# A change to a kernel

A Trainium2 kernel in Tile. Each change is traced through the code before it is run; then its result is given, and at the end why.

## The inputs

From the reference program:

~~~python
D_MODEL = 1024
BATCH = 1
SEQ = 1024
DEPTH = 1
CHUNK = 64
Q_BLOCK = 128
A_HEADS = 8
A_HEAD_DIM = 64
A_WIDTH = A_HEADS * A_HEAD_DIM
KV_LATENT = 128
IDX_HEADS = 8
IDX_DIM = 64
TOPK_MAX = 256
B_HEADS = 8
B_HEAD_DIM = 64
B_WIDTH = B_HEADS * B_HEAD_DIM
W_LORA = 64
A_LORA = 64
G_LORA = 128
D_FF = 4 * D_MODEL
RMS_EPS = 1e-6
GN_EPS = 64e-5
N_IN_A = A_WIDTH + KV_LATENT + IDX_HEADS * IDX_DIM + IDX_DIM + IDX_HEADS
N_IN_B = 3 * B_WIDTH + W_LORA + A_LORA + G_LORA
N_IN = N_IN_A + N_IN_B
MIX_WIDTH = A_WIDTH + B_WIDTH
kernel_name = 'hybrid_dsa_rwkv7_adaln_block'
_first_inputs = setup_inputs
~~~

The reference program's inputs, by name, type and shape:

~~~text
x: float32 [1, 1024, 1024]
c: float32 [1, 1024]
w_ada: float32 [1, 1024, 6144]
b_ada: float32 [1, 6144]
g_mix: float32 [1, 1024]
g_ffn: float32 [1, 1024]
w_in: float32 [1, 1024, 3016]
g_q: float32 [1, 64]
g_k: float32 [1, 64]
g_kv: float32 [1, 128]
w_uk: float32 [1, 128, 8, 64]
w_uv: float32 [1, 128, 8, 64]
mu_shift: float32 [1, 1792]
w0: float32 [1, 512]
w2: float32 [1, 64, 512]
a0: float32 [1, 512]
a2: float32 [1, 64, 512]
g2: float32 [1, 128, 512]
k_k: float32 [1, 512]
k_a: float32 [1, 512]
r_k: float32 [1, 8, 64]
ln_w: float32 [1, 512]
ln_b: float32 [1, 512]
w_out: float32 [1, 1024, 1024]
w_ff1: float32 [1, 1024, 4096]
w_ff2: float32 [1, 4096, 1024]
~~~

## The kernel

This version passes the check below. Parts that the changes do not touch are left out, as marked.

~~~python
import concourse.bass as bass
import concourse.tile as tile
from concourse import mybir
F32 = mybir.dt.float32
F32R = mybir.dt.float32r
BF16 = mybir.dt.bfloat16
I32 = mybir.dt.int32
AF = mybir.ActivationFunctionType
ALU = mybir.AluOpType
AX = mybir.AxisListType
PSUM = bass.MemoryType.PSUM
S = 1024
D = 1024
HALF = 512
FF = 4096
TOPK = 256
NEG = -1.0e30
EM05 = 0.6065306597126334
RMS_EPS = 1e-6
GN_EPS = 64e-5
LB = 1
XB = 1
OFF_B = 1224
C_Q, C_LAT, C_QI, C_KI = 0, 512, 640, 1152
PC = {}
# ... lines 26 to 30 left out
NPC = _n
CC = {}
_n = 0
for _name, _w in (("ident", 128), ("oblk", 128), ("tri", 128), ("zmask", 128), ("yinit", 256), ("ind", 32), ("sel", 128),
                  ("dmat", 128), ("cdiag", 128)):
    CC[_name] = (_n, _w)
    _n += _w
NCC = _n
def make_consts():
    import numpy as np
    c = np.zeros((128, NCC), np.float32)
    def put(name, a):
        o, w = CC[name]
        c[:, o:o + w] = a
    p = np.arange(128)
    put("ident", np.eye(128))
    put("oblk", (p[:, None] // 64 == p[None, :] // 64))
    same = p[:, None] // 64 == p[None, :] // 64
# ... lines 49 to 71 left out
MARKS, MK = [], [None]
def body(tc, I, out, dbg=None):
    nc = tc.nc
    V, G, A, T = nc.vector, nc.gpsimd, nc.scalar, nc.tensor
    from contextlib import ExitStack
    ctx = ExitStack()
    def mmul(out, lhsT, rhs, start=True, stop=True, **kw):
        r = T.matmul(out, lhsT, rhs, start=start, stop=stop, **kw)
        if MK[0]:
            MARKS.append((MK[0], int(r.ins.name.split("-")[1])))
            MK[0] = None
        return r
    def mark(n):
        MK[0] = n
    cst = ctx.enter_context(tc.tile_pool(name="cst", bufs=1))
    per = ctx.enter_context(tc.tile_pool(name="per", bufs=1))
    wp = ctx.enter_context(tc.tile_pool(name="wp", bufs=2))
    hp = ctx.enter_context(tc.tile_pool(name="hp", bufs=1))
    dp_cm = tc.tile_pool(name="dp", bufs=1)
    dp = dp_cm.__enter__()
    pm = ctx.enter_context(tc.tile_pool(name="pm", bufs=1, space=PSUM))
    BANKS = dict(mm=2, dx=1, f=2, c=2, o=1)
    def pst(tag):
        return pm.tile([128, 512], F32, name="ps_" + tag, tag=tag, bufs=BANKS[tag])
    con = cst.tile([128, NCC], F32, name="con")
    prm = cst.tile([128, NPC], F32, name="prm")
    nc.sync.dma_start(prm, I["prm"])
    nc.sync.dma_start(con, I["con"])
    def C(name, a=0, b=None):
        o, w = CC[name]
        return con[:, o + a:o + (w if b is None else b)]
    def P(name, a=0, b=None):
        o, w = PC[name]
        return prm[:, o + a:o + (w if b is None else b)]
    ident = C("ident")
    ones128 = cst.tile([128, 128], F32, name="ones128")
    V.memset(ones128, 1.0)
    epsr = cst.tile([128, 1], F32, name="epsr")
    V.memset(epsr, RMS_EPS)
    epsg = cst.tile([128, 1], F32, name="epsg")
    V.memset(epsg, GN_EPS)
    dmat = cst.tile([128, 128], BF16, name="dmat")
    V.tensor_copy(dmat, C("dmat"))
    nsl = cst.tile([128, 8, 128], BF16, name="nsl")
    for h in range(8):
        G.tensor_scalar(nsl[:, h, :], ident, -2.0 * 2.0 ** -(h + 1), 1.0, ALU.mult, ALU.mult)
    omu = cst.tile([128, 14], F32, name="omu")
    V.tensor_scalar(omu, P("mu"), -1.0, 1.0, ALU.mult, ALU.add)
    oka = cst.tile([128, 4], F32, name="oka")
    V.tensor_scalar(oka, P("k_a"), -1.0, 1.0, ALU.mult, ALU.add)
    gqk = cst.tile([128, 1], F32, name="gqk")
    V.tensor_tensor(gqk, P("g_q"), P("g_k"), ALU.mult)
    V.tensor_scalar(gqk, gqk, 0.125, None, ALU.mult)
    w2a = cst.tile([65, 512], F32, name="w2a")
    nc.sync.dma_start(w2a[0:64], I["w2"])
    nc.sync.dma_start(w2a[64:65], I["w0"])
    a2w = cst.tile([128, 512], F32, name="a2w")
    nc.sync.dma_start(a2w[64:128], I["a2"])
    g2w = cst.tile([128, 512], F32, name="g2w")
    nc.sync.dma_start(g2w, I["g2"])
    mod = per.tile([128, 48], F32, name="mod")
    lastp = per.tile([128, 2, 14], F32, name="lastp")
    V.memset(lastp[:, 0, :], 0.0)
    Hst = [per.tile([128, 2, 64], F32, name=f"H{j}") for j in range(4)]
    for j in range(4):
        V.memset(Hst[j], 0.0)
    wn = [per.tile([128, 4, 8], F32, name=f"wn{i}") for i in range(2)]
    mixd = tc.dram_tile([8, 128, S], F32, name="mixd")
    khd = tc.dram_tile([4, 128, S], F32, name="khd")
    qhd = tc.dram_tile([2, 4, 128, HALF], F32, name="qhd")
    rkvd = tc.dram_tile([12, 128, S], F32, name="rkvd")
    xwd = tc.dram_tile([128, S], F32, name="xwd")
    sgd = tc.dram_tile([128, S], F32, name="sgd")
    rnd = tc.dram_tile([8, S], F32, name="rnd")
    ssd = tc.dram_tile([8, S], F32, name="ssd")
    qid = tc.dram_tile([4, 128, S], F32, name="qid")
    kid = tc.dram_tile([64, S], F32, name="kid")
    vd = tc.dram_tile([S, 512], F32, name="vd")
    csil = cst.tile([128, 8, 32], F32, name="csil")
    V.memset(csil, 0.0)
    A.activation(csil[:, :, 0], P("c"), AF.Silu)
    g1 = per.tile([128, 16], F32, name="g1")
    def modulation(j, rp, bufs):
        mark('mod')
        pc = pst("dx")
        for nb in range(8):
            raw = rp.tile([128, 8, 128], F32, name="wraw", tag="wraw", bufs=bufs)
            col = j * 1024 + nb * 128
            nc.sync.dma_start(raw, I["w_ada"][:, col:col + 128].rearrange("(k p) n -> p k n", p=128))
            ps = pst("mm")
            for k in range(8):
                g = k % 4
                mmul(ps[32 * g:32 * g + 32, 0:128], csil[:, k, :], raw[:, k, :], start=(k < 4), stop=(k >= 4),
                     tile_position=(0, 32 * g))
            row = wp.tile([128, 128], F32, name="mrow", tag="mrow", bufs=2)
            A.copy(row, ps[:, 0:128])
            mmul(pc[:, nb:nb + 1], row, ones128[:, 0:1])
        V.tensor_tensor(mod[:, 8 * j:8 * j + 8], pc[:, 0:8], P("b_ada", 8 * j, 8 * j + 8), ALU.add)
    def mod_scale(n):
        sc = mod[:, 8:16] if n == 0 else mod[:, 32:40]
        gg = P("g_mix") if n == 0 else P("g_ffn")
        V.scalar_tensor_tensor(g1[:, 8 * n:8 * n + 8], sc, 1.0, gg, ALU.add, ALU.mult)
    def h_tiles(hp=hp):
        hh = hp.tile([128, 8, HALF], F32R, name="hh", tag="hh", bufs=1)
        hl = hp.tile([128, 8, HALF], F32R, name="hl", tag="hl", bufs=1)
        return hh, hl
    def norm_in(hf, xp, nb, tag):
        mark('norm%d' % hf)
        hh, hl = h_tiles()
        for tt in range(4):
            xin = xp.tile([128, D], F32, name="xin", tag="xin", bufs=nb)
            nc.sync.dma_start(xin, I["x"][hf * HALF + tt * 128:hf * HALF + tt * 128 + 128, :])
            jk = dp.tile([128, D], BF16, name="njk", tag="shy", bufs=2)
            ss = dp.tile([128, 2], F32, name="nss", tag="nss", bufs=2)
            A.activation(jk, xin, AF.Square, accum_out=ss[:, 0:1])
            A.activation(ss[:, 1:2], ss[:, 0:1], AF.Sqrt, scale=1.0 / D, bias=epsr)
            V.reciprocal(ss[:, 1:2], ss[:, 1:2])
            V.tensor_scalar(xin, xin, ss[:, 1:2], None, ALU.mult)
            for kk in range(2):
                ps = pst(tag)
                for k in range(4):
                    T.transpose(ps[:, k * 128:(k + 1) * 128], xin[:, (kk * 4 + k) * 128:(kk * 4 + k + 1) * 128], ident)
                v = xp.tile([128, 4, 128], F32, name="nv", tag="nv", bufs=nb)
                for k in range(4):
                    kx = kk * 4 + k
                    V.tensor_scalar(v[:, k, :], ps[:, k * 128:k * 128 + 128], g1[:, kx:kx + 1], mod[:, kx:kx + 1],
                                    ALU.mult, ALU.add)
                dst = (slice(None), slice(kk * 4, kk * 4 + 4), slice(tt * 128, tt * 128 + 128))
                A.copy(hh[dst], v)
                G.tensor_tensor(hl[dst], v, hh[dst].bitcast(F32), ALU.subtract)
        return hh, hl
    def load_xT(hf, xp):
        xT = xp.tile([128, 8, HALF], F32, name="xT", tag="xT", bufs=1)
        for tt in range(4):
            xin = xp.tile([128, D], F32, name="xin2", tag="xin2", bufs=XB)
            nc.sync.dma_start(xin, I["x"][hf * HALF + tt * 128:hf * HALF + tt * 128 + 128, :])
            for kk in range(2):
                ps = pst("dx")
                for k in range(4):
                    T.transpose(ps[:, k * 128:(k + 1) * 128], xin[:, (kk * 4 + k) * 128:(kk * 4 + k + 1) * 128], ident)
                A.copy(xT[:, kk * 4:kk * 4 + 4, tt * 128:tt * 128 + 128], ps.rearrange("p (k t) -> p k t", k=4))
        return xT
    def norm_T(xT, n, xp, hp):
        ps = pst("dx")
        for k in range(8):
            sq = xp.tile([128, HALF], F32, name="sq", tag="s2", bufs=3)
            A.activation(sq, xT[:, k, :], AF.Square)
            g = k % 4
            mmul(ps[32 * g:32 * g + 32, :], ones128[:, 0:32], sq, start=(k < 4), stop=(k >= 4),
                 tile_position=(0, 32 * g))
        part = xp.tile([128, HALF], F32, name="part", tag="s2", bufs=3)
        A.copy(part, ps)
        ps2 = pst("dx")
        mmul(ps2, C("sel"), part)
        rn = xp.tile([128, HALF], F32, name="rn", tag="rn", bufs=1)
        A.activation(rn, ps2, AF.Sqrt, scale=1.0 / D, bias=epsr)
        V.reciprocal(rn, rn)
        hh, hl = h_tiles(hp)
        for k in range(8):
            v = xp.tile([128, HALF], F32, name="hv", tag="s2", bufs=3)
            V.tensor_tensor(v, xT[:, k, :], rn, ALU.mult)
            V.tensor_scalar(v, v, g1[:, 8 * n + k:8 * n + k + 1], mod[:, 24 * n + k:24 * n + k + 1], ALU.mult, ALU.add)
            A.copy(hh[:, k, :], v)
            V.tensor_tensor(hl[:, k, :], v, hh[:, k, :].bitcast(F32), ALU.subtract)
        return hh, hl
    def load_w(w, row0, nk, col0, M):
        raw = wp.tile([128, 8, 128], F32, name="wraw", tag="wraw", bufs=2)
        nc.sync.dma_start(raw[:, 0:nk, 0:M],
                          w[row0:row0 + nk * 128, col0:col0 + M].rearrange("(k p) n -> p k n", p=128))
        hi = wp.tile([128, 8, 128], F32R, name="whi", tag="whi", bufs=2)
        lo = wp.tile([128, 8, 128], F32R, name="wlo", tag="wlo", bufs=2)
        A.copy(hi[:, 0:nk, 0:M], raw[:, 0:nk, 0:M])
        G.tensor_tensor(lo[:, 0:nk, 0:M], raw[:, 0:nk, 0:M], hi[:, 0:nk, 0:M].bitcast(F32), ALU.subtract)
        return hi, lo
    def dense(w, row0, nk, col0, M, rh, rl):
        hi, lo = load_w(w, row0, nk, col0, M)
        ps = pst("mm")
        for k in range(nk):
            mmul(ps[0:M], hi[:, k, 0:M], rh(k), start=(k == 0), stop=False)
            mmul(ps[0:M], hi[:, k, 0:M], rl(k), start=False, stop=False)
            mmul(ps[0:M], lo[:, k, 0:M], rh(k), start=False, stop=(k == nk - 1))
        return ps
    def proj(hf, hT, col0, M):
        return dense(I["w_in"], 0, 8, col0, M, lambda k: hT[0][:, k, :], lambda k: hT[1][:, k, :])
    def shifted(hf, hT, mi, col0, dst=None):
        ps = proj(hf, hT, OFF_B + col0, 128)
        t1 = dp.tile([128, HALF], F32, name="sh1", tag="sh1", bufs=2)
        A.activation(t1, ps, AF.Identity, scale=omu[:, mi:mi + 1])
        y = dst if dst is not None else dp.tile([128, HALF], F32, name="shy", tag="shy", bufs=2)
        mu = P("mu", mi, mi + 1)
        V.scalar_tensor_tensor(y[:, 1:HALF], ps[:, 0:HALF - 1], mu, t1[:, 1:HALF], ALU.mult, ALU.add)
        V.scalar_tensor_tensor(y[:, 0:1], lastp[:, hf, mi:mi + 1], mu, t1[:, 0:1], ALU.mult, ALU.add)
        if hf == 0:
            A.copy(lastp[:, 1, mi:mi + 1], ps[:, HALF - 1:HALF])
        return y
    def stat(ps, src, j):
        mmul(ps[0:8, :], C("ind", 8 * j, 8 * j + 8), src, start=(j == 0), stop=(j == 3))
    def inverse(ps, sl, floor, scale, bias):
        st = dp.tile([8, HALF], F32, name="stt", tag="fsq", bufs=2)
        A.copy(st, ps[0:8, :])
        nc.sync.dma_start(ssd[:, sl], st)
        r = dp.tile([128, 32], F32, name="sti", tag="sti", bufs=2)
        nc.sync.dma_start(r, ssd[:, sl].rearrange("r (q n) -> r q n", n=32))
        A.activation(r, r, AF.Sqrt, scale=scale, bias=bias)
        if floor:
            V.tensor_scalar(r, r, floor, None, ALU.max)
        V.reciprocal(r, r)
        nc.sync.dma_start(rnd[:, sl].rearrange("r (q n) -> r q n", n=32), r)
    def spread(dst, j, sl):
        for h in range(2):
            nc.sync.dma_start(dst[h * 64:h * 64 + 64], rnd[2 * j + h:2 * j + h + 1, sl].to_broadcast([64, HALF]))
    def rwkv_proj(hf, hT):
        mark('bproj%d' % hf)
        sl = slice(hf * HALF, hf * HALF + HALF)
        pss = pst("dx")
        for i, nm in ((1, "k"), (0, "r"), (2, "v")):
            if i == 0:
                y = shifted(hf, hT, 0, 1536)
                A.activation(y[0:64], y[0:64], AF.Tanh)
                nc.sync.dma_start(xwd[:, sl], y)
                y = shifted(hf, hT, 1, 1664)
                A.activation(y, y, AF.Sigmoid)
                nc.sync.dma_start(sgd[:, sl], y)
            for j in range(4):
                y = shifted(hf, hT, 2 + i * 4 + j, i * 512 + j * 128)
                nc.sync.dma_start(rkvd[i * 4 + j, :, sl], y)
                if i == 1:
                    sq = dp.tile([128, HALF], F32, name="fsq", tag="fsq", bufs=2)
                    A.activation(sq, y, AF.Square, scale=P("k_k", j, j + 1))
                    stat(pss, sq, j)
            if i == 1:
                inverse(pss, sl, 1e-12, 1.0, 0.0)
    def c3(x):
        return x.rearrange("p (c t) -> p c t", t=64)
    def flat(x):
        return x.rearrange("p a b -> p (a b)")
    def rwkv_feat(hf, j, L4, bd, gp, rp):
        mark('feat%d%d' % (hf, j))
        tw, xa, sg = L4
        sl = slice(hf * HALF, hf * HALF + HALF)
        def tmp(nm, tag=None, bufs=1):
            return rp.tile([128, HALF], F32, name=nm, tag=tag or nm, bufs=bufs)
        rT, kT = tmp("rT"), tmp("kT")
        v2 = rp.tile([128, 8, 2, 64], F32, name="v2", tag="v2", bufs=1)
        nc.sync.dma_start(kT, rkvd[4 + j, :, sl])
        nc.sync.dma_start(rT, rkvd[j, :, sl])
        for d in range(2):
            nc.sync.dma_start(v2[:, :, d, :], c3(rkvd[8 + j, :, sl]))
        KR, Lb = (gp.tile([128, 8, 2, 64], F32, name=n, tag=n, bufs=2) for n in ("KR", "Lb"))
        WC = gp.tile([128, 8], F32, name="WC", tag="WC", bufs=2)
        bvs = gp.tile([128, HALF], F32, name="bvs", tag="bvs", bufs=3)
        sig = rp.tile([128, 4, 128], F32, name="sig", tag="sig", bufs=1)
        ps = pst("f")
        for tt in range(4):
            mmul(ps[:, tt * 128:tt * 128 + 128], tw[:, tt * 128:tt * 128 + 128], w2a[:, j * 128:j * 128 + 128])
        A.activation(sig, ps.rearrange("p (a b) -> p a b", a=4), AF.Sigmoid)
        prn = tmp("prn")
        spread(prn, j, sl)
        kap = tmp("kap")
        V.scalar_tensor_tensor(kap, kT, P("k_k", j, j + 1), prn, ALU.mult, ALU.mult)
        pa = pst("f")
        mmul(pa, a2w[64:128, j * 128:j * 128 + 128], xa[64:128, :])
        aT = tmp("aT")
        A.activation(aT, pa, AF.Sigmoid, bias=P("a0", j, j + 1))
        kp = tmp("kp")
        A.activation(kp, aT, AF.Identity, scale=P("k_a", j, j + 1), bias=oka[:, j:j + 1])
        G.tensor_tensor(kp, kp, kT, ALU.mult)
        bT = aT
        G.tensor_tensor(bT, kap, aT, ALU.mult)
        rk = tmp("rk", "Bh")
        V.scalar_tensor_tensor(rk, rT, P("r_k", j, j + 1), kp, ALU.mult, ALU.mult)
        pb = pst("f")
        mmul(pb, C("oblk"), rk)
        V.tensor_tensor(c3(bvs), c3(pb), v2[:, :, 0, :], ALU.mult)
        pw = pst("f")
        for tt in range(4):
            mmul(pw[:, tt * 128:tt * 128 + 128], sig[:, tt, :], C("tri"))
        wi, wr = tmp("wincl"), tmp("wrec", bufs=2)
        A.activation(wi, pw, AF.Exp, scale=-EM05)
        A.activation(wr, pw, AF.Exp, scale=EM05)
        wi3 = c3(wi)
        V.tensor_copy(WC, wi3[:, :, 63])
        V.tensor_tensor(KR[:, :, 0, 1:64], c3(kap)[:, :, 1:64], wi3[:, :, 0:63], ALU.mult)
        V.tensor_copy(KR[:, :, 0, 0], c3(kap)[:, :, 0])
        G.tensor_tensor(KR[:, :, 1, :], c3(rT), wi3, ALU.mult)
        Bh, Kh = tmp("Bh"), wr
        V.tensor_tensor(Bh, bT, wr, ALU.mult)
        G.tensor_tensor(Kh, kp, wr, ALU.mult)
        gram(Bh, KR, Lb, "f")
        BKs = rp.tile([128, 8, 2, 64], F32, name="BKs", tag="BKs", bufs=1)
        wcb = WC.unsqueeze(2).to_broadcast([128, 8, 64])
        G.tensor_tensor(BKs[:, :, 0, :], c3(Bh), wcb, ALU.mult)
        G.tensor_tensor(BKs[:, :, 1, :], c3(Kh), wcb, ALU.mult)
        return dict(KR=KR, Lb=Lb, WC=WC, bvs=bvs, Kh=Kh, BKs=BKs, v2=v2, **{n: t[j % len(t)] for n, t in bd.items()})
    def gram(src, KR, dst, tag):
        for u in (0, 4):
            pz = pst(tag)
            for c in range(4):
                cc = u + c
                for h in range(2):
                    r = slice(h * 64, h * 64 + 64)
                    mmul(pz[r, c * 128:c * 128 + 128], src[r, cc * 64:cc * 64 + 64], flat(KR[r, cc, :, :]),
                         tile_position=(h * 64, h * 64))
            V.tensor_tensor(dst[:, u:u + 4, :, :].rearrange("p a b c -> p a (b c)"),
                            pz.rearrange("p (a b) -> p a b", a=4),
                            C("zmask").unsqueeze(1).to_broadcast([128, 4, 128]), ALU.mult)
    def rwkv_feat2(hf, j, R, gp):
        R["Mt"] = Mt = gp.tile([128, 8, 2, 64], F32, name="Mt", tag="Mt", bufs=1)
        R["BKn"] = BKn = gp.tile([128, 8, 128], F32, name="BKn", tag="BKn", bufs=1)
        R["UV"] = UV = gp.tile([128, 8, 128], F32, name="UV", tag="UV", bufs=1)
# ... lines 382 to 396 left out
    def rwkv_inv(hf, j, R, rp):
        mark('inv%d%d' % (hf, j))
        Lb, TT = R["Lb"], R["TT"]
        Ld = rp.tile([128, 8, 32], F32, name="Ld", tag="Ld", bufs=1)
# ... lines 401 to 404 left out
        Lu = rp.tile([128, 32, 32], F32, name="Lu", tag="Lu", bufs=1)
        V.transpose(Lu, Ld.rearrange("p u t -> p t u").unsqueeze(2).to_broadcast([128, 32, 4, 8]))
        Y = rp.tile([128, 32, 8], F32, name="Y", tag="Y", bufs=1)
        V.tensor_copy(Y.rearrange("p a b -> p (a b)"), C("yinit"))
        tmp = rp.tile([128, 128], F32, name="ytmp", tag="ytmp", bufs=1)
# ... lines 410 to 421 left out
        AT = rp.tile([128, 8, 32], F32, name="AT", tag="AT", bufs=1)
# ... lines 423 to 426 left out
        Gs = rp.tile([128, 8, 32], F32, name="Gs", tag="Gs", bufs=1)
# ... lines 428 to 444 left out
    def rwkv_chain(hf, j, R, rp):
# ... lines 446 to 448 left out
        On = rp.tile([128, 4, 2, 64], F32, name="On", tag="On", bufs=2)
        for c in range(8):
# ... lines 451 to 458 left out
            for h in range(2):
                A.copy(Ub[h * 64:h * 64 + 64, h, :], pu[0:64, h * 64:h * 64 + 64])
            mmul(ph[:, 0:128], BKn[:, c, :], UV[:, c, :])
            mmul(px[64:128, 0:128], Lb[:, c, 1, :], flat(Ub), start=False, stop=True, tile_position=(0, 64),
# ... lines 463 to 467 left out
            p = (c % 2) * 64
            A.copy(On[p:p + 64, c // 2, :, :].rearrange("p b c -> p (b c)"), px[64:128, 0:128])
        return On
    def rwkv_out(hf, j, R, On, sg, rp):
        mark('rout%d%d' % (hf, j))
        O16 = On.rearrange("p a c d -> p (a c) d")
        st = rp.tile([128, 2, 8], F32, name="gst", tag="gst", bufs=2)
        V.tensor_reduce(st[:, 0, :], O16, AX.X, ALU.add)
        V.tensor_scalar(st[:, 0, :], st[:, 0, :], 1.0 / 64, None, ALU.mult)
        V.tensor_tensor(O16, O16, st[:, 0, :].unsqueeze(2).to_broadcast([128, 8, 64]), ALU.subtract)
        sq = rp.tile([128, 8, 64], F32, name="gsq", tag="gsq", bufs=1)
        A.activation(sq, O16, AF.Square)
        V.tensor_reduce(st[:, 1, :], sq, AX.X, ALU.add)
        A.activation(st[:, 1, :], st[:, 1, :], AF.Sqrt, scale=1.0 / 64, bias=epsg)
        V.reciprocal(st[:, 1, :], st[:, 1, :])
        G.tensor_tensor(O16, O16, st[:, 1, :].unsqueeze(2).to_broadcast([128, 8, 64]), ALU.mult)
        pn = pst("c")
        for cp in range(4):
            T.transpose(pn[:, cp * 128:cp * 128 + 128], On[:, cp, :, :].rearrange("p a b -> p (a b)"), ident)
        ob = rp.tile([128, HALF], F32, name="ob", tag="gsq", bufs=1)
        A.activation(ob, pn, AF.Identity, scale=P("ln_w", j, j + 1), bias=P("ln_b", j, j + 1))
        G.tensor_tensor(ob, ob, R["bvs"], ALU.add)
        pg = pst("c")
# ... lines 491 to 493 left out
    def attn_proj(hf, hT):
        mark('aproj%d' % hf)
        t0 = hf * HALF
        sl = slice(t0, t0 + HALF)
        def t2(nm, tag, bufs=2):
            return dp.tile([128, HALF], F32, name=nm, tag=tag, bufs=bufs)
        def stats(x, j, pss):
            s2 = t2("asq", "fsq")
            A.activation(s2, x, AF.Square)
            stat(pss, s2, j)
        def rescale(pss, gcol, dst):
            inverse(pss, sl, None, 1.0 / 64, epsr)
            for j in range(4):
                y = t2("ary", "shy")
                nc.sync.dma_start(y, dst(j))
                pb = t2("arb", "sh1")
                spread(pb, j, sl)
                if gcol is None:
                    V.tensor_tensor(y, y, pb, ALU.mult)
                else:
                    V.scalar_tensor_tensor(y, y, gcol, pb, ALU.mult, ALU.mult)
                nc.sync.dma_start(dst(j), y)
        ps = proj(hf, hT, C_KI, 72)
        kx = t2("kx", "shy")
        A.copy(kx[0:72], ps[0:72])
        nc.sync.dma_start(kid[:, sl], kx[0:64])
        pw = pst("dx")
        for tt in range(4):
            T.transpose(pw[:, tt * 128:tt * 128 + 72], kx[0:72, tt * 128:tt * 128 + 128], ident[0:72, 0:72])
        A.mul(wn[hf], pw.rearrange("p (a b) -> p a b", a=4)[:, :, 64:72], 512.0 ** -0.5)
        for j in range(4):
            ps = proj(hf, hT, C_QI + j * 128, 128)
            qr = t2("qir", "shy")
            A.copy(qr, ps)
            nc.sync.dma_start(qid[j, :, sl], qr)
        ps = proj(hf, hT, C_LAT, 128)
        craw = t2("craw", "shy")
        A.copy(craw, ps)
        sq = t2("asq", "fsq")
        A.activation(sq, ps, AF.Square)
        pc = pst("dx")
        mmul(pc, ones128, sq)
        rn = t2("arn", "arn", 1)
        A.activation(rn, pc, AF.Sqrt, scale=1.0 / 128, bias=epsr)
        V.reciprocal(rn, rn)
        cT = t2("cT", "cT", 1)
        V.scalar_tensor_tensor(cT, craw, P("g_kv"), rn, ALU.mult, ALU.mult)
        wkv = wp.tile([128, 2, 512], F32, name="wkv", tag="wraw", bufs=2)
        nc.sync.dma_start(wkv[:, 0, :], I["w_uk"])
        nc.sync.dma_start(wkv[:, 1, :], I["w_uv"])
        pss = pst("dx")
        for j in range(4):
            pk = pst("mm")
            mmul(pk, wkv[:, 0, j * 128:j * 128 + 128], cT)
            kr = t2("kr0", "shy")
            A.copy(kr, pk)
            stats(kr, j, pss)
            nc.sync.dma_start(khd[j, :, sl], kr)
        for tt in range(4):
            pv = pst("mm")
            mmul(pv, cT[:, tt * 128:tt * 128 + 128], wkv[:, 1, :])
            vs = t2("vs", "sh1")
            A.copy(vs, pv)
            nc.sync.dma_start(vd[t0 + tt * 128:t0 + tt * 128 + 128, :], vs)
        rescale(pss, None, lambda j: khd[j, :, sl])
        pss = pst("dx")
        for j in range(4):
            ps = proj(hf, hT, C_Q + j * 128, 128)
            qr = t2("qr0", "shy")
            A.copy(qr, ps)
            stats(qr, j, pss)
            nc.sync.dma_start(qhd[hf, j], qr)
        rescale(pss, gqk, lambda j: qhd[hf, j])
    def indexer(hf, ap, mp):
        mark('idx%d' % hf)
        def width(b):
            return (4 * hf + b + 1) * 128
        masks = []
        for b in range(4):
            mk = mp.tile([128, width(b)], BF16, name=f"mk{b}", tag=f"mk{b}", bufs=1)
            masks.append(mk)
        blocks = [b for b in range(4) if 4 * hf + b >= 2]
        for b in range(4):
            if b not in blocks:
                W = width(b)
# ... lines 579 to 583 left out
        SW = (hf + 1) * HALF
        kir = ap.tile([128, S], F32, name="kir", tag="kir", bufs=1)
        for r in (0, 64):
            nc.sync.dma_start(kir[r:r + 64, 0:SW], kid[:, 0:SW])
        kiH = ap.tile([128, S], F32R, name="kiH", tag="kiH", bufs=1)
        kiL = ap.tile([64, S], F32R, name="kiL", tag="kiL", bufs=1)
        A.copy(kiH[:, 0:SW], kir[:, 0:SW])
        V.tensor_tensor(kiL[:, 0:SW], kir[0:64, 0:SW], kiH[0:64, 0:SW].bitcast(F32), ALU.subtract)
        for b in blocks:
            s_ = ap.tile([128, width(b)], F32, name=f"sc{b}", tag=f"sc{b}", bufs=1)
            sc[b] = s_
        for h in range(8):
            qr = ap.tile([64, HALF], F32, name="iqr", tag="iqr", bufs=2)
            nc.sync.dma_start(qr, qid[h // 2, (h % 2) * 64:(h % 2) * 64 + 64, hf * HALF:hf * HALF + HALF])
            qs = ap.tile([128, HALF], F32R, name="iqs", tag="iqs", bufs=2)
            A.copy(qs[0:64], qr)
            V.tensor_tensor(qs[64:128], qr, qs[0:64].bitcast(F32), ALU.subtract)
            for b in blocks:
                W = width(b)
                s_ = sc[b]
                for c0 in range(0, W, 512):
# ... lines 605 to 609 left out
                    rl = ap.tile([128, 512], F32, name="rl", tag="rl", bufs=3)
                    A.activation(rl[:, 0:n], ps[:, 0:n], AF.Relu)
                    if h == 0:
                        V.tensor_scalar(s_[:, c0:c0 + n], rl[:, 0:n], wn[hf][:, b, 0:1], None, ALU.mult)
                    else:
                        V.scalar_tensor_tensor(s_[:, c0:c0 + n], rl[:, 0:n], wn[hf][:, b, h:h + 1],
                                               s_[:, c0:c0 + n], ALU.mult, ALU.add)
# ... lines 617 to 621 left out
        jk = ap.tile([128, S], BF16, name="jk", tag="jk", bufs=1)
        jka = ap.tile([128, S], BF16, name="jka", tag="jka", bufs=1)
        def small(nm, n, dt=F32):
            return ap.tile([128, n], dt, name=nm, tag=nm, bufs=1)
        top = {}
        for b in vb:
            tp = ap.tile([128, width(b)], BF16, name=f"top{b}", tag=f"top{b}", bufs=1)
# ... lines 629 to 677 left out
        zer = ap.tile([128, S], BF16, name="zer", tag="zer", bufs=1)
        V.memset(zer, 0.0)
        for i, b in enumerate(blocks):
            W = width(b)
# ... lines 682 to 687 left out
            eq = ap.tile([128, S], BF16, name="eq", tag="eq", bufs=1)
# ... lines 689 to 694 left out
    def attention(hf, masks, ap):
        mark('attn%d' % hf)
        SW = (hf + 1) * HALF
        klo = [ap.tile([65, S], F32R, name=f"klo{h}", tag=f"klo{h}", bufs=1) for h in range(2)]
        qlo = [ap.tile([65, HALF], F32R, name=f"q2{h}", tag=f"q2{h}", bufs=1) for h in range(2)]
        for h in range(2):
            G.dma_start(klo[h][64:65, :], I["spos"])
        for j in range(4):
            vj = ap.tile([128, 8, 128], F32, name="vj", tag="vj", bufs=1)
# ... lines 704 to 706 left out
            for h in range(2):
                hr = slice(h * 64, h * 64 + 64)
                kr = ap.tile([128, S], F32, name="kr", tag="kr", bufs=1)
                nc.sync.dma_start(kr[0:64, 0:SW], khd[j, hr, 0:SW])
                nc.sync.dma_start(kr[64:128, 0:SW], khd[j, hr, 0:SW])
                k1 = ap.tile([128, S], F32R, name=f"kh{h}", tag=f"kh{h}", bufs=1)
# ... lines 713 to 715 left out
                qr = ap.tile([64, HALF], F32, name="qr", tag="qr", bufs=2)
                nc.sync.dma_start(qr, qhd[hf, j, hr, :])
                q1 = ap.tile([128, HALF], F32R, name=f"qs{h}", tag=f"qs{h}", bufs=1)
# ... lines 719 to 725 left out
            for b in range(4):
                i = 4 * hf + b
                W = (i + 1) * 128
                tq = slice(b * 128, b * 128 + 128)
                PT = []
                for h in range(2):
                    hd = 2 * j + h
                    L = ap.tile([128, S], F32, name="L", tag="L", bufs=2)
                    m2 = ap.tile([128, 4], F32, name="m2", tag="m2", bufs=4)
# ... lines 735 to 746 left out
                    if npc == 2:
                        V.tensor_scalar(m2[:, 2:3], m2[:, 0:1], m2[:, 1:2], -1.0, ALU.max, ALU.mult)
                    else:
                        V.tensor_scalar(m2[:, 2:3], m2[:, 0:1], -1.0, None, ALU.mult)
                    A.activation(L[:, 0:W], L[:, 0:W], AF.Exp, bias=m2[:, 2:3], accum_out=m2[:, 3:4])
                    V.reciprocal(m2[:, 3:4], m2[:, 3:4])
                    G.tensor_scalar(L[:, 0:W], L[:, 0:W], m2[:, 3:4], 1.0, ALU.mult, ALU.mult)
                    pT = ap.tile([128, S], F32, name=f"PT{h}", tag=f"PT{h}", bufs=1)
                    for pc in range(npc):
# ... lines 756 to 758 left out
                        for s in range(n // 128):
                            T.transpose(px[:, s * 128:s * 128 + 128], L[:, c0 + s * 128:c0 + s * 128 + 128], ident)
                        (A.copy if (pc + h) % 2 else V.tensor_copy)(pT[:, c0:c0 + n], px[:, 0:n])
                    PT.append(pT)
                for s in range(i + 1):
# ... lines 764 to 766 left out
            oa = ap.tile([128, HALF], F32, name="oa", tag="oa", bufs=2)
            A.copy(oa, po)
            nc.sync.dma_start(mixd[j, :, hf * HALF:hf * HALF + HALF], oa)
    def out_proj(hf, xp, hp):
        mark('oproj%d' % hf)
        xT = load_xT(hf, xp)
        mh = hp.tile([128, 8, HALF], F32R, name="hh", tag="hh", bufs=1)
        ml = hp.tile([128, 8, HALF], F32R, name="hl", tag="hl", bufs=1)
        for k in range(8):
            v = xp.tile([128, HALF], F32, name="hv", tag="s2", bufs=3)
            nc.sync.dma_start(v, mixd[k, :, hf * HALF:hf * HALF + HALF])
            A.copy(mh[:, k, :], v)
            V.tensor_tensor(ml[:, k, :], v, mh[:, k, :].bitcast(F32), ALU.subtract)
        for d in range(8):
            ps = dense(I["w_out"], 0, 8, d * 128, 128, lambda k: mh[:, k, :], lambda k: ml[:, k, :])
            V.scalar_tensor_tensor(xT[:, d, :], ps, mod[:, 16 + d:17 + d], xT[:, d, :], ALU.mult, ALU.add)
        return xT
    def ffn(hf, xT, fp, xp, hp):
        mark('ffn%d' % hf)
        hT = norm_T(xT, 1, xp, hp)
        GF = 4
        for fg in range(FF // 128 // GF):
            uh, ul = [], []
            for f in range(GF):
                ps = dense(I["w_ff1"], 0, 8, (fg * GF + f) * 128, 128,
                           lambda k: hT[0][:, k, :], lambda k: hT[1][:, k, :])
                r = fp.tile([128, HALF], F32, name="ur", tag="s2", bufs=3)
                A.activation(r, ps, AF.Relu)
                a = fp.tile([128, HALF], F32R, name="uh", tag="uh", bufs=6)
                b = fp.tile([128, HALF], F32R, name="ul", tag="ul", bufs=6)
                A.activation(a, r, AF.Square)
                V.tensor_tensor(r, r, r, ALU.mult)
                V.tensor_tensor(b, r, a.bitcast(F32), ALU.subtract)
                uh.append(a)
                ul.append(b)
            for d in range(8):
                ps = dense(I["w_ff2"], fg * GF * 128, GF, d * 128, 128, lambda k: uh[k], lambda k: ul[k])
                V.scalar_tensor_tensor(xT[:, d, :], ps, mod[:, 40 + d:41 + d], xT[:, d, :], ALU.mult, ALU.add)
        for tt in range(4):
            o = xp.tile([128, D], F32, name="xout", tag="xin2", bufs=XB)
            for kk in range(2):
                ps = pst("f" if hf else "dx")
                for k in range(4):
                    T.transpose(ps[:, k * 128:k * 128 + 128], xT[:, kk * 4 + k, tt * 128:tt * 128 + 128], ident)
                (A.copy if kk else V.tensor_copy)(o[:, kk * 512:kk * 512 + 512], ps)
            nc.sync.dma_start(out[0, hf * HALF + tt * 128:hf * HALF + tt * 128 + 128, :], o)
    with tc.tile_pool(name="m0", bufs=1, reuse_waits="tile") as xp:
        modulation(1, xp, 12)
        modulation(0, xp, 12)
        mod_scale(0)
    with tc.tile_pool(name="nx", bufs=1, reuse_waits="tile") as xp:
        hT0 = norm_in(0, xp, 2, "f")
    dpc = [hT0, None]
    def rwkv(hf):
        with tc.tile_pool(name=f"rg{hf}", bufs=1, reuse_waits="tile") as gp:
            with tc.tile_pool(name=f"rf{hf}", bufs=1, reuse_waits="tile") as rp:
                sl = slice(hf * HALF, hf * HALF + HALF)
                tw = rp.tile([65, HALF], F32, name="tw", tag="tw")
                xa = rp.tile([128, HALF], F32, name="xa", tag="xa")
                sg = rp.tile([128, HALF], F32, name="sg", tag="sg")
                G.memset(tw[64:65], 1.0)
                nc.sync.dma_start(tw[0:64], xwd[0:64, sl])
                nc.sync.dma_start(xa[64:128], xwd[64:128, sl])
                nc.sync.dma_start(sg, sgd[:, sl])
                bd = dict(Vbd=[gp.tile([128, 8, 2, 64], F32, name="Vbd")],
                          TT=[gp.tile([128, 8, 64], F32, name=f"TT{i}") for i in range(2)],
                          Xb=[gp.tile([128, 2, 64], F32, name=f"Xb{i}") for i in range(2)],
                          Ub=[gp.tile([128, 2, 64], F32, name=f"Ub{i}") for i in range(2)])
                for ts in bd.values():
                    for t in ts:
                        G.memset(t, 0.0)
                L4 = (tw, xa, sg)
                R, On = {}, {}
                R[0] = rwkv_feat(hf, 0, L4, bd, gp, rp)
                rwkv_inv(hf, 0, R[0], rp)
                R[1] = rwkv_feat(hf, 1, L4, bd, gp, rp)
                for j in range(4):
                    rwkv_feat2(hf, j, R[j], gp)
                    On[j] = rwkv_chain(hf, j, R[j], rp)
                    if j > 0:
                        rwkv_out(hf, j - 1, R[j - 1], On[j - 1], sg, rp)
                    if j < 3:
                        rwkv_inv(hf, j + 1, R[j + 1], rp)
                    if j < 2:
                        R[j + 2] = rwkv_feat(hf, j + 2, L4, bd, gp, rp)
                rwkv_out(hf, 3, R[3], On[3], sg, rp)
    def attn(hf):
        with tc.tile_pool(name=f"mk{hf}", bufs=1, reuse_waits="tile") as mp:
            with tc.tile_pool(name=f"ix{hf}", bufs=1, reuse_waits="tile") as ap:
                masks = indexer(hf, ap, mp)
            with tc.tile_pool(name=f"at{hf}", bufs=1, reuse_waits="tile") as ap:
                attention(hf, masks, ap)
    rwkv_proj(0, hT0)
    rwkv(0)
    attn_proj(0, hT0)
    attn(0)
    hT1 = norm_in(1, dp, 1, "dx")
    rwkv_proj(1, hT1)
    rwkv(1)
    attn_proj(1, hT1)
    dp_cm.__exit__(None, None, None)
    with tc.tile_pool(name="ff0", bufs=1, reuse_waits="tile") as fp:
        attn(1)
        for j in range(2, 6):
            modulation(j, wp, 2)
        mod_scale(1)
        with tc.tile_pool(name="ff1", bufs=1, reuse_waits="tile") as fq:
            ffn(0, out_proj(0, fp, hp), fp, fp, hp)
            ffn(1, out_proj(1, fq, fq), fp, fq, fq)
    ctx.close()
def _layout(inp):
    import numpy as np
    def cols(a):
        a = np.asarray(a, np.float32).reshape(-1)
        return a.reshape(-1, 128).T
    mu = np.asarray(inp["mu_shift"]).reshape(-1)
    order = np.concatenate([mu[1536:1664], mu[1664:1792], mu[0:1536]])
    parts = dict(g_mix=cols(inp["g_mix"]), g_ffn=cols(inp["g_ffn"]), b_ada=cols(inp["b_ada"]), c=cols(inp["c"]),
                 mu=cols(order), k_k=cols(inp["k_k"]), k_a=cols(inp["k_a"]), r_k=cols(inp["r_k"]),
                 ln_w=cols(inp["ln_w"]), ln_b=cols(inp["ln_b"]), a0=cols(inp["a0"]),
                 g_q=np.tile(np.asarray(inp["g_q"]).reshape(-1, 1), (2, 1)),
                 g_k=np.tile(np.asarray(inp["g_k"]).reshape(-1, 1), (2, 1)),
                 g_kv=np.asarray(inp["g_kv"]).reshape(-1, 1))
    prm = np.zeros((128, NPC), np.float32)
    for n, a in parts.items():
        o, w = PC[n]
        prm[:, o:o + w] = a
    arr = dict(x=np.asarray(inp["x"])[0], w_ada=np.asarray(inp["w_ada"])[0], w_in=np.asarray(inp["w_in"])[0],
               w_out=np.asarray(inp["w_out"])[0], w_ff1=np.asarray(inp["w_ff1"])[0],
               w_ff2=np.asarray(inp["w_ff2"])[0], w2=np.asarray(inp["w2"])[0], w0=np.asarray(inp["w0"]).reshape(1, 512),
               a2=np.asarray(inp["a2"])[0], g2=np.asarray(inp["g2"])[0],
               w_uk=np.asarray(inp["w_uk"])[0].reshape(128, 512), w_uv=np.asarray(inp["w_uv"])[0].reshape(128, 512),
               prm=prm, con=make_consts(), spos=np.arange(S, dtype=np.float32).reshape(1, S))
    return {k: np.ascontiguousarray(v) for k, v in arr.items()}
def kernel(**inputs):
# ... lines 902 to 906 left out
    arrays, I = {}, {}
    for n, a in arr.items():
        arrays[f"in_{n}_dram"] = a
        I[n] = nc.dram_tensor(f"in_{n}_dram", a.shape, mybir.dt.from_np(a.dtype), kind="ExternalInput").ap()
    out = nc.dram_tensor("out_0_dram", (1, S, D), F32, kind="ExternalOutput").ap()
# ... lines 912 to 916 left out
~~~

## The check

Each version is built for the chip and then run in the instruction-level simulator with its race detector on. The run must end, and the outputs must be finite and agree with the reference within bounds. A version can fail by a data race, a semaphore race, a deadlock, NaN or inf, wrong values, a read of memory that it has not written, or a refusal by the build. The simulator fills memory that was never written with NaN and refuses most reads of bytes that still belong to an earlier tile. Tile gives a tile its slot at its first write; tiles of one tag take their slots in the order in which the code first writes them, while other ready work may be reordered; a deadlock over slots is found when the kernel is built.

## Change 1, to the kernel above

~~~diff
--- before.py
+++ after.py
@@ -19,7 +19,8 @@
 RMS_EPS = 1e-6
 GN_EPS = 64e-5
 LB = 1
-XB = 1
+SB = 2
+UB = 4
 OFF_B = 1224
 C_Q, C_LAT, C_QI, C_KI = 0, 512, 640, 1152
 PC = {}
@@ -203,23 +204,24 @@
     def load_xT(hf, xp):
         xT = xp.tile([128, 8, HALF], F32, name="xT", tag="xT", bufs=1)
         for tt in range(4):
-            xin = xp.tile([128, D], F32, name="xin2", tag="xin2", bufs=XB)
-            nc.sync.dma_start(xin, I["x"][hf * HALF + tt * 128:hf * HALF + tt * 128 + 128, :])
             for kk in range(2):
+                xin = xp.tile([128, HALF], F32, name="xin2", tag="s2", bufs=SB)
+                row = hf * HALF + tt * 128
+                nc.sync.dma_start(xin, I["x"][row:row + 128, kk * 512:kk * 512 + 512])
                 ps = pst("dx")
                 for k in range(4):
-                    T.transpose(ps[:, k * 128:(k + 1) * 128], xin[:, (kk * 4 + k) * 128:(kk * 4 + k + 1) * 128], ident)
+                    T.transpose(ps[:, k * 128:(k + 1) * 128], xin[:, k * 128:(k + 1) * 128], ident)
                 A.copy(xT[:, kk * 4:kk * 4 + 4, tt * 128:tt * 128 + 128], ps.rearrange("p (k t) -> p k t", k=4))
         return xT
     def norm_T(xT, n, xp, hp):
         ps = pst("dx")
         for k in range(8):
-            sq = xp.tile([128, HALF], F32, name="sq", tag="s2", bufs=3)
+            sq = xp.tile([128, HALF], F32, name="sq", tag="s2", bufs=SB)
             A.activation(sq, xT[:, k, :], AF.Square)
             g = k % 4
             mmul(ps[32 * g:32 * g + 32, :], ones128[:, 0:32], sq, start=(k < 4), stop=(k >= 4),
                  tile_position=(0, 32 * g))
-        part = xp.tile([128, HALF], F32, name="part", tag="s2", bufs=3)
+        part = xp.tile([128, HALF], F32, name="part", tag="s2", bufs=SB)
         A.copy(part, ps)
         ps2 = pst("dx")
         mmul(ps2, C("sel"), part)
@@ -228,7 +230,7 @@
         V.reciprocal(rn, rn)
         hh, hl = h_tiles(hp)
         for k in range(8):
-            v = xp.tile([128, HALF], F32, name="hv", tag="s2", bufs=3)
+            v = xp.tile([128, HALF], F32, name="hv", tag="s2", bufs=SB)
             V.tensor_tensor(v, xT[:, k, :], rn, ALU.mult)
             V.tensor_scalar(v, v, g1[:, 8 * n + k:8 * n + k + 1], mod[:, 24 * n + k:24 * n + k + 1], ALU.mult, ALU.add)
             A.copy(hh[:, k, :], v)
@@ -320,12 +322,12 @@
         KR, Lb = (gp.tile([128, 8, 2, 64], F32, name=n, tag=n, bufs=2) for n in ("KR", "Lb"))
         WC = gp.tile([128, 8], F32, name="WC", tag="WC", bufs=2)
         bvs = gp.tile([128, HALF], F32, name="bvs", tag="bvs", bufs=3)
-        sig = rp.tile([128, 4, 128], F32, name="sig", tag="sig", bufs=1)
+        sig = rp.tile([128, 4, 128], F32, name="sig", tag="wincl", bufs=1)
         ps = pst("f")
         for tt in range(4):
             mmul(ps[:, tt * 128:tt * 128 + 128], tw[:, tt * 128:tt * 128 + 128], w2a[:, j * 128:j * 128 + 128])
         A.activation(sig, ps.rearrange("p (a b) -> p a b", a=4), AF.Sigmoid)
-        prn = tmp("prn")
+        prn = tmp("prn", "aT")
         spread(prn, j, sl)
         kap = tmp("kap")
         V.scalar_tensor_tensor(kap, kT, P("k_k", j, j + 1), prn, ALU.mult, ALU.mult)
@@ -773,7 +775,7 @@
         mh = hp.tile([128, 8, HALF], F32R, name="hh", tag="hh", bufs=1)
         ml = hp.tile([128, 8, HALF], F32R, name="hl", tag="hl", bufs=1)
         for k in range(8):
-            v = xp.tile([128, HALF], F32, name="hv", tag="s2", bufs=3)
+            v = xp.tile([128, HALF], F32, name="hv", tag="s2", bufs=SB)
             nc.sync.dma_start(v, mixd[k, :, hf * HALF:hf * HALF + HALF])
             A.copy(mh[:, k, :], v)
             V.tensor_tensor(ml[:, k, :], v, mh[:, k, :].bitcast(F32), ALU.subtract)
@@ -781,19 +783,21 @@
             ps = dense(I["w_out"], 0, 8, d * 128, 128, lambda k: mh[:, k, :], lambda k: ml[:, k, :])
             V.scalar_tensor_tensor(xT[:, d, :], ps, mod[:, 16 + d:17 + d], xT[:, d, :], ALU.mult, ALU.add)
         return xT
-    def ffn(hf, xT, fp, xp, hp):
+    def ffn(hf, xT, hT, fp, xp, hook=None):
         mark('ffn%d' % hf)
-        hT = norm_T(xT, 1, xp, hp)
         GF = 4
         for fg in range(FF // 128 // GF):
+            if hook and fg == 6:
+                hook()
+                mark('ffn%d' % hf)
             uh, ul = [], []
             for f in range(GF):
                 ps = dense(I["w_ff1"], 0, 8, (fg * GF + f) * 128, 128,
                            lambda k: hT[0][:, k, :], lambda k: hT[1][:, k, :])
-                r = fp.tile([128, HALF], F32, name="ur", tag="s2", bufs=3)
+                r = fp.tile([128, HALF], F32, name="ur", tag="s2", bufs=SB)
                 A.activation(r, ps, AF.Relu)
-                a = fp.tile([128, HALF], F32R, name="uh", tag="uh", bufs=6)
-                b = fp.tile([128, HALF], F32R, name="ul", tag="ul", bufs=6)
+                a = fp.tile([128, HALF], F32R, name="uh", tag="uh", bufs=UB)
+                b = fp.tile([128, HALF], F32R, name="ul", tag="ul", bufs=UB)
                 A.activation(a, r, AF.Square)
                 V.tensor_tensor(r, r, r, ALU.mult)
                 V.tensor_tensor(b, r, a.bitcast(F32), ALU.subtract)
@@ -803,13 +807,14 @@
                 ps = dense(I["w_ff2"], fg * GF * 128, GF, d * 128, 128, lambda k: uh[k], lambda k: ul[k])
                 V.scalar_tensor_tensor(xT[:, d, :], ps, mod[:, 40 + d:41 + d], xT[:, d, :], ALU.mult, ALU.add)
         for tt in range(4):
-            o = xp.tile([128, D], F32, name="xout", tag="xin2", bufs=XB)
             for kk in range(2):
+                o = xp.tile([128, HALF], F32, name="xout", tag="s2", bufs=SB)
                 ps = pst("f" if hf else "dx")
                 for k in range(4):
                     T.transpose(ps[:, k * 128:k * 128 + 128], xT[:, kk * 4 + k, tt * 128:tt * 128 + 128], ident)
-                (A.copy if kk else V.tensor_copy)(o[:, kk * 512:kk * 512 + 512], ps)
-            nc.sync.dma_start(out[0, hf * HALF + tt * 128:hf * HALF + tt * 128 + 128, :], o)
+                (A.copy if kk else V.tensor_copy)(o, ps)
+                row = hf * HALF + tt * 128
+                nc.sync.dma_start(out[0, row:row + 128, kk * 512:kk * 512 + 512], o)
     with tc.tile_pool(name="m0", bufs=1, reuse_waits="tile") as xp:
         modulation(1, xp, 12)
         modulation(0, xp, 12)
@@ -859,20 +864,25 @@
     rwkv_proj(0, hT0)
     rwkv(0)
     attn_proj(0, hT0)
+    for j in range(2, 6):
+        modulation(j, wp, 2)
+    mod_scale(1)
+    hT1 = norm_in(1, dp, 1, "dx")
     attn(0)
-    hT1 = norm_in(1, dp, 1, "dx")
     rwkv_proj(1, hT1)
-    rwkv(1)
     attn_proj(1, hT1)
     dp_cm.__exit__(None, None, None)
     with tc.tile_pool(name="ff0", bufs=1, reuse_waits="tile") as fp:
+        rwkv(1)
         attn(1)
-        for j in range(2, 6):
-            modulation(j, wp, 2)
-        mod_scale(1)
         with tc.tile_pool(name="ff1", bufs=1, reuse_waits="tile") as fq:
-            ffn(0, out_proj(0, fp, hp), fp, fp, hp)
-            ffn(1, out_proj(1, fq, fq), fp, fq, fq)
+            st = []
+            def second():
+                xT = out_proj(1, fq, fq)
+                st.extend([xT, norm_T(xT, 1, fq, fq)])
+            xT = out_proj(0, fp, hp)
+            ffn(0, xT, norm_T(xT, 1, fp, hp), fp, fp, second)
+            ffn(1, st[0], st[1], fp, fq)
     ctx.close()
 def _layout(inp):
     import numpy as np
~~~

### Trace

**1. Hunks in order.**
- `XB` is replaced by `SB = 2` and `UB = 4`.
- `load_xT` loads half rows `[128, 512]` into tag `s2`; tag `xin2` disappears.
- `norm_T` and `out_proj` take `s2` at 2 slots instead of 3.
- `rwkv_feat`: `sig` moves to tag `wincl` and `prn` to tag `aT`, each with one slot.
- `ffn` receives `hT` and a hook, takes `uh`/`ul` at 4 slots instead of 6, and writes `xout` as two half rows in `s2`.
- The driver moves modulations 2 to 5 and `norm_in(1)` ahead of `attn(0)`.
- `rwkv(1)` moves behind `attn_proj(1)`, inside pool `ff0`.
- The second half's `out_proj` and `norm_T` run inside the first half's `ffn`, at `fg == 6`.

**2. Half-row load.** For hf=1, tt=3, kk=1, `row` is 512+384 = 896. The source is rows 896..1023, columns 512..1023. The four transposes read `xin[:, k * 128:(k + 1) * 128]`, ending at column 512. They land in `xT[:, 4:8, 384:512]`, the same mapping as before. Two slots suffice because each tile is finished with after its four transposes. Closed.

**3. `s2` at two slots.** In `norm_T`, each `sq` is read by one matmul and the next trip takes the other slot. `part` needs one earlier `sq` released, and its matmul already stands earlier on the PE. `ps2` needs the only `dx` bank, released by `A.copy(part, ps)`. Each `hv` is finished with by the `hl` subtraction. No cycle appears.

**4. `uh`/`ul` at four slots.** One group makes four `a` and four `b`, and all are read until d=7. At fg=1, f=0, `a` waits for the fg=0 matmuls on `uh[0]`, which precede this group's matmuls on the PE. With two `mm` banks, the f=0 and f=1 products can wait in PSUM without blocking an older reader. Four slots equal `GF`, so no reader needs a fifth tile. Closed.

**5. `sig` in `wincl`.** `sig` is written by the Sigmoid and last read by `mmul(pw[:, ...], sig[:, tt, :], C("tri"))`. `wi` is first written by `A.activation(wi, pw, AF.Exp, scale=-EM05)`, which depends on those matmuls. Both are 2048 bytes per partition. In the next call, `sig` waits for `wi`'s readers (`WC`, `KR`), all older. Closed.

**6. `prn` in `aT`.** `prn` is read only by the `kap` instruction. `aT` is first written later, by the Sigmoid of `pa`. `pa` needs an `f` bank, but its matmul does not need `aT`. The next call's `prn` waits for `Bh = bT * wr`, which is older. Closed as to slots; the contents of `prn` come in step 9.

**7. Moved modulation and `norm_in(1)`.** `modulation(j, wp, 2)` uses the same `wraw` slots, with `pc` in `dx`, and `pc` is read out before the next j. `mod_scale(1)` writes `g1[:, 8:16]` from `mod[:, 32:40]`, produced at j=4. `norm_in(1)` reads `g1[:, 0:8]` and `mod[:, 0:8]`, both earlier. `hh`/`hl` have one slot in `hp`; the `hT0` readers are in `rwkv_proj(0)` and `attn_proj(0)`, both earlier. `hT1` then lives across `attn(0)`, which receives no `hT`. Closed.

**8. Hook and space.** `second()` allocates `xT`, `s2`, `rn`, `hh`, `hl` in `fq`, while the running `ffn(0)` holds its tiles in `fp` and `hp`. `mh` and the later `hh` share one slot in `fq`; the `out_proj` matmuls on `mh` precede `norm_T`'s use of `xT`. `st` is filled at fg=6, before `ffn(1, st[0], st[1], fp, fq)`. On space, `ff0` (xT 16, s2 4, rn 2, uh 8, ul 8 KiB) now overlaps `rwkv(1)` in place of `dp`. The parts of `rwkv_feat2`, `rwkv_inv` and `rwkv_chain` left out may allocate, so that total cannot be formed.

**9. `rwkv(1)` behind `attn_proj(1)`: do its DRAM inputs survive?** The reads are `xwd`, `sgd`, `rkvd` and, through `spread(prn, j, sl)`, `rnd`. The first three are written only in `rwkv_proj`. For `rnd` the writer is `inverse`: `nc.sync.dma_start(rnd[:, sl].rearrange(...), r)`.

For hf=1, `sl` is 512:1024. `rwkv_proj(1)` calls `inverse(pss, sl, 1e-12, 1.0, 0.0)`, so all eight rows of `rnd[:, 512:1024]` hold 1/‖k·k_k‖. Then `attn_proj(1)` calls `rescale` twice, for kh and then for qh. Each begins with `inverse(pss, sl, None, 1.0 / 64, epsr)` on the same slice and the same eight rows. After the second, the slice holds 1/rms(q) of the attention queries.

Then `rwkv(1)` runs `spread(prn, 0, sl)`, which reads `rnd[0:1, 512:1024]` and `rnd[1:2, 512:1024]`. No line between rewrites the key norms. The first half is safe: `rwkv(0)` still precedes `attn_proj(0)`. The reads are of written bytes, and the conflict lies in program order on a Tile DRAM tile, so it is wrong data and not a race.

**10. How large is the error?** `kap = kT * k_k * prn` should be a unit vector per 64-row head. With 1/rms(q) = 8/‖q‖, its length becomes 8·‖k·k_k‖/‖q‖. Both q and k are columns of the same `w_in` product; if their scales are comparable, the length is roughly 5 to 8.

`bT = kap * aT` carries the same factor, so the rank-one removal a·kap·kapᵀ is scaled by about 25 to 60. Where the correct factor 1−a lies between 0 and 1, the new one is near −10 to −30 along the key at a ≈ 0.5.

**11. Does it stay finite?** The recurrence runs 512 tokens in eight chunks of 64, carrying the state in `Hst[j]`. The per-token decay is exp(−0.607·sigmoid), never below about 0.545. For random keys in 64 dimensions, the state's energy changes by 1+(f²−1)·u, with u near 1/64. For f between −10 and −30 that is an average factor of about 2.5 to 15 per token.

Even after decay, a net exponent of a few tenths per token over 512 tokens reaches the fp32 limit near e^88. `A.activation(sq, O16, AF.Square)` overflows at half that exponent. Keys that share a direction grow faster. Once infinite, the mean subtraction in `rwkv_out` gives inf − inf. With stronger decay or a smaller key scale the values would stay finite and merely be wrong; the input scales are not printed, so this remains an estimate.

**12. Weighing.** The slot changes, the hook and the moved modulation all close. The certain fault is `rnd[:, 512:1024]` overwritten by `attn_proj(1)` before `rwkv(1)` reads it, on every schedule. A refusal over space is possible but not shown. The un-normalised `kap` makes the second half's recurrence expansive, so an overflow to inf and NaN is the likelier symptom, with finite wrong values as the alternative.

Verdict before the run: it produces NaN or inf (chance of passing: 3 in 100).

### Result

The version produced NaN or inf.

~~~text
NonfiniteError: ytmp_6117 has 242 nonfinite elements, 3.501157407407408%
~~~

## Trying a fix

Step 9 found it: `rnd[:, 512:1024]` holds query norms when `rwkv(1)` reads it. The 242 nonfinite elements in `ytmp_6117` (3.50%) likely show `rwkv_inv` overflowing on oversized `kap`, before step 11's state. The attention norms need their own DRAM tile, which keeps the new order.

~~~diff
--- before.py
+++ after.py
@@ -145,4 +145,5 @@
     sgd = tc.dram_tile([128, S], F32, name="sgd")
     rnd = tc.dram_tile([8, S], F32, name="rnd")
+    rna = tc.dram_tile([8, S], F32, name="rna")
     ssd = tc.dram_tile([8, S], F32, name="ssd")
     qid = tc.dram_tile([4, 128, S], F32, name="qid")
@@ -269,5 +270,5 @@
     def stat(ps, src, j):
         mmul(ps[0:8, :], C("ind", 8 * j, 8 * j + 8), src, start=(j == 0), stop=(j == 3))
-    def inverse(ps, sl, floor, scale, bias):
+    def inverse(ps, sl, floor, scale, bias, store=rnd):
         st = dp.tile([8, HALF], F32, name="stt", tag="fsq", bufs=2)
         A.copy(st, ps[0:8, :])
@@ -279,8 +280,8 @@
             V.tensor_scalar(r, r, floor, None, ALU.max)
         V.reciprocal(r, r)
-        nc.sync.dma_start(rnd[:, sl].rearrange("r (q n) -> r q n", n=32), r)
-    def spread(dst, j, sl):
+        nc.sync.dma_start(store[:, sl].rearrange("r (q n) -> r q n", n=32), r)
+    def spread(dst, j, sl, store=rnd):
         for h in range(2):
-            nc.sync.dma_start(dst[h * 64:h * 64 + 64], rnd[2 * j + h:2 * j + h + 1, sl].to_broadcast([64, HALF]))
+            nc.sync.dma_start(dst[h * 64:h * 64 + 64], store[2 * j + h:2 * j + h + 1, sl].to_broadcast([64, HALF]))
     def rwkv_proj(hf, hT):
         mark('bproj%d' % hf)
@@ -505,10 +506,10 @@
             stat(pss, s2, j)
         def rescale(pss, gcol, dst):
-            inverse(pss, sl, None, 1.0 / 64, epsr)
+            inverse(pss, sl, None, 1.0 / 64, epsr, rna)
             for j in range(4):
                 y = t2("ary", "shy")
                 nc.sync.dma_start(y, dst(j))
                 pb = t2("arb", "sh1")
-                spread(pb, j, sl)
+                spread(pb, j, sl, rna)
                 if gcol is None:
                     V.tensor_tensor(y, y, pb, ALU.mult)
~~~

After the patch only `rwkv_proj` writes `rnd`, so `rwkv(1)` reads the key norms that `rwkv_proj(1)` stored. `rescale` writes and reads `rna` for keys and then queries, in program order. `ssd` stays shared because each `inverse` reads it back before the next use. The new tile adds 32 KiB of DRAM and no SBUF or PSUM slot. The build already went through; what remains is a later fault in the hook that the overflow hid. Chance of passing: 88 in 100.

The patched version passed the check.

The run confirms that `rna` cures the overwrite: `rwkv(1)` gets the key norms again and the moved order stays, though the patched version was not run on a chip. It gives up no part of the change. That only `rwkv_proj` writes `rnd` after the patch is read from the printed lines; the left-out lines of `body` were not checked for it. That the overflow came from `kap` inside `rwkv_inv` was marked likely, since the lines that compute with `ytmp` are left out; the pass fits it but does not show where it began.

## Why change 1 failed

The deciding rule is program order: a read gets the last write to its bytes that stands before it. Tile keeps that order, so no race appears. Before the change `rwkv(1)` stood ahead of `attn_proj(1)`, and that order alone protected the read. A chip would compute with the same wrong norms; whether it too reaches inf is not run.

The trace in hindsight. The verdict before the run was right, and step 9 decided it. Step 11 likely placed the overflow too late: "`A.activation(sq, O16, AF.Square)` overflows at half that exponent" is not where it surfaced. The message names the scratch tile of `rwkv_inv`, which runs before the chain and the output norm of its own `j`. The printed lines of `rwkv_inv` take `Lb` and do not touch `Hst[j]`, so step 11's growth of the state over 512 tokens is likely not what the message shows. Step 10's ratio and step 11's growth rates rested on guessed input scales. Step 8 left the space total open because of lines left out; the patched version adds only a DRAM tile and passes, so space, the two-slot `s2`, the four-slot `uh`/`ul` and the hook are settled for this check.

To carry over. When a phase is moved past another, list every tile that both use, in DRAM or on the chip, and check, slice by slice, which write is now the last before each read.
